# A change to a kernel

A Trainium2 kernel in Tile for eight cores. Each change is traced through the code before it is run; then its result is given, and at the end why.

## The inputs

From the reference program:

~~~python
D_MODEL = 2048
BATCH = 1
SEQ = 256
DEPTH = 1
PLE_DIM = 256
D_CONV = D_MODEL // 2
CONV_K = 3
D_REC = D_MODEL // 2
HG_HEAD_DIM = 128
HG_HEADS = D_REC // HG_HEAD_DIM
HG_VDIM = D_REC // HG_HEADS
CHUNK = 64
EPS = 1e-6
LB_FLOOR = 1e-30
IN_SPLITS = [D_CONV, D_CONV, D_CONV, D_CONV,
             D_REC, D_REC, D_REC, D_REC,
             D_MODEL, D_MODEL]
IN_COLS = sum(IN_SPLITS)
kernel_name = "hybrid_shortconv_hgrn2_gated_merge"
_drawn_inputs = setup_float32
def setup_float32(seed: int = 0) -> dict:
    key = jax.random.key(0)
    ks = jax.random.split(key, 16)
    f32 = jnp.float32
    nrm = lambda k, shp: jax.random.normal(k, shp, f32)
    return {
        "x": nrm(ks[0], (BATCH, SEQ, D_MODEL)),
        "p": nrm(ks[1], (DEPTH, BATCH, SEQ, PLE_DIM)),
        "norm_mix_g": 1.0 + 0.02 * nrm(ks[2], (DEPTH, D_MODEL)),
        "w_in": nrm(ks[3], (DEPTH, D_MODEL, IN_COLS)) * D_MODEL ** -0.5,
        "conv_w": nrm(ks[4], (DEPTH, CONV_K, D_CONV)) * CONV_K ** -0.5,
        "lb_param": 0.1 * nrm(ks[5], (DEPTH, D_REC)),
        "hg_norm_g": 1.0 + 0.02 * nrm(ks[6], (DEPTH, D_REC)),
        "w_a_out": nrm(ks[7], (DEPTH, D_CONV, D_MODEL)) * D_CONV ** -0.5,
        "w_b_out": nrm(ks[8], (DEPTH, D_REC, D_MODEL)) * D_REC ** -0.5,
        "w_o": nrm(ks[9], (DEPTH, D_MODEL, D_MODEL)) * D_MODEL ** -0.5,
        "ple_norm_g": 1.0 + 0.02 * nrm(ks[10], (DEPTH, D_MODEL)),
        "w_ple_gate": nrm(ks[11], (DEPTH, D_MODEL, D_MODEL)) * D_MODEL ** -0.5,
        "w_ple_proj": nrm(ks[12], (DEPTH, PLE_DIM, D_MODEL)) * PLE_DIM ** -0.5,
        "final_norm_g": 1.0 + 0.02 * nrm(ks[13], (D_MODEL,)),
    }
def setup_float32(seed=0):
    import zlib
    import numpy as np
    out = dict(_drawn_inputs(seed))
    spreads = {}
    factors = {'norm_mix_g': 4.066,
     'hg_norm_g': 64.0,
     'ple_norm_g': 64.0,
     'final_norm_g': 7.689,
     'p': 8.0,
     'w_ple_gate': 8.0,
     'w_ple_proj': 8.0}
    for name, (base, spread) in spreads.items():
        noise = np.random.default_rng([zlib.crc32(name.encode()), seed]).standard_normal(out[name].shape)
        drawn = base * np.exp(spread * noise) if base else spread * noise
        out[name] = __import__('jax').numpy.asarray(drawn.astype(out[name].dtype))
    for name, factor in factors.items():
        out[name] = (out[name] * factor).astype(out[name].dtype)
    return out
def setup_inputs():
    return {k: jnp.asarray(v).astype(jnp.bfloat16) for k, v in setup_float32(0).items()}
~~~

## The kernel

This version passes the check below.

~~~python
import ml_dtypes
import numpy as np
import concourse.bass as bass
from concourse import mybir
from concourse.kernels.custom_comms.operand import DstId, remote_transfer
from concourse.libnrt import PhysicalAddress, get_dma_mask_from_physical, logical_to_physical_core_id
FULL = ("core_a", "core_b", "hbm")
BF = mybir.dt.bfloat16
F32 = mybir.dt.float32
U8 = mybir.dt.uint8
ACTF = mybir.ActivationFunctionType
ALU = mybir.AluOpType
EPS = 1e-6
LEVELS = (0, 1, 2, 4, 8, 16, 32, 64)
def input_shard_spec():
    cols = (None, None, FULL)
    return {
        "w_a_out": cols,
        "w_b_out": cols,
        "w_o": cols,
        "w_ple_gate": cols,
        "w_ple_proj": cols,
        "conv_w": cols,
        "hg_norm_g": (None, FULL),
        "ple_norm_g": (None, FULL),
        "final_norm_g": (FULL,),
    }
def _constants():
    s = np.arange(128)[:, None]
    t = np.arange(128)[None, :]
    lev = np.full((128, 128), 255)
    for i, b in enumerate(LEVELS):
        if b == 0:
            mk = s == t
        else:
            mk = (s // (2 * b) == t // (2 * b)) & ((s // b) % 2 == 0) & ((t // b) % 2 == 1)
        lev[mk] = i
    return lev.astype(np.uint8)
def _engines(src, dst, taken, n):
    free = get_dma_mask_from_physical(src, dst) & ~taken
    mine = [e for e in range(16) if free >> e & 1][:n]
    assert len(mine) == n
    return sum(1 << e for e in mine)
def kernel(tc, ins, outs):
    nc = tc.nc
    out = outs[0]
    V, S, G, T, SP = nc.vector, nc.scalar, nc.gpsimd, nc.tensor, nc.sync
    masks_d = nc.inline_tensor(_constants(), name="hg_levels")
    ident_d = nc.inline_tensor(np.eye(128).astype(ml_dtypes.bfloat16), name="ident_bf")
    pid = SP.partition_id()
    with (
        tc.sbuf_pool(name="w", bufs=1) as wp,
        tc.sbuf_pool(name="act", bufs=1) as ap,
        tc.sbuf_pool(name="tmp", bufs=2) as tp,
        tc.psum_pool(name="ps", bufs=4) as pp,
    ):
        ya_all = ap.tile([128, 8, 256], BF, name="ya_all")
        yb_all = ap.tile([128, 8, 256], BF, name="yb_all")
        m_all = [ap.tile([128, 8, 2, 64], BF, name=f"m_all{h}") for h in range(4)]
        z_all = [ap.tile([128, 8, 2, 128], BF, name=f"z_all{h}") for h in range(2)]
        s_all = [ap.tile([128, 8, 1], F32, name=f"s_all{h}") for h in range(2)]
        cuts = (0, 144, 256)
        widths = (144, 112)
        o_all = [[ap.tile([128, 8, w // 2 + 1], F32, name=f"o_all{h}{n}") for n, w in enumerate(widths)] for h in range(2)]
        L = [ap.tile([128, 2, 256], F32 if i == 0 else BF, name=f"L{i}") for i in range(4)]
        shared = [*L, ya_all, yb_all, *m_all, *z_all, *s_all, *o_all[0], *o_all[1]]
        x0 = ins["x"][0]
        xtm = ap.tile([128, 2, 2048], BF, name="xtm")
        xv = x0.rearrange("(h p) d -> p h d", p=128)
        ident = wp.tile([128, 128], BF, name="ident")
        identf = wp.tile([128, 128], F32, name="identf")
        masks = wp.tile([128, len(LEVELS), 128], U8, name="masks")
        grow = ap.tile([16, 128], BF, name="grow")
        rows = ap.tile([32, 128], BF, name="rows")
        warm = ap.tile([128, 256], BF, name="warm")
        wact = ap.tile([128, 1], F32, name="wact")
        S.dma_start(out=grow[:], in_=ins["norm_mix_g"][0].rearrange("(a p) -> a p", p=128))
        S.dma_start(out=ident[:], in_=ident_d[:, :])
        V.memset(warm[:], 0.0)
        V.memset(rows[:], 0.0)
        S.activation(wact[:], warm[:, 0:1], ACTF.Sigmoid)
        wiv = ins["w_in"][0].rearrange("(a p) n -> p a n", p=128)
        def wtile():
            return wp.tile([128, 8, 256], BF, name="wt", tag="wt", bufs=4)
        def pair_cols(s0, s1):
            return pid * 128 + (pid % 2) * ((s1 - s0) * 1024 - 128) + s0 * 1024
        phases = [pair_cols(4, 5), pair_cols(6, 7), pair_cols(0, 2), pair_cols(1, 3), pid * 256 + 8192, pid * 256 + 10240]
        wt = []
        def load_w(i, gate=None):
            t = wtile()
            if gate is not None:
                V.tensor_copy(t[0:1, 0, 0:1], gate)
            a = 8 * (i % 2)
            SP.dma_start(out=t[:], in_=wiv[:, a:a + 8, bass.ds(phases[i // 2], 256)])
            wt.append(t)
        def load_rows(dst, src, gate=None):
            v = ins[src][0].rearrange("(a p) n -> p a n", p=128)
            if gate is not None:
                V.tensor_copy(dst[0:1, 0, 0:1], gate)
            SP.dma_start(out=dst, in_=v)
        def load_x(c):
            SP.dma_start(out=xtm[:, :, c * 512:(c + 1) * 512], in_=xv[:, :, c * 512:(c + 1) * 512])
        def load_w0(c):
            SP.dma_start(out=wt[c // 2][:, (c % 2) * 4:(c % 2) * 4 + 4, :],
                         in_=wiv[:, 4 * c:4 * c + 4, bass.ds(phases[0], 256)])
        wt += [wtile(), wtile()]
        load_x(0)
        load_w0(0)
        load_x(1)
        load_x(2)
        load_w0(1)
        load_x(3)
        load_w0(2)
        load_w0(3)
        for i in range(2, 4):
            load_w(i)
        lev = wp.tile([128, 128], U8, name="lev")
        g3row = wp.tile([1, 256], BF, name="g3row")
        SP.dma_start(out=lev[:], in_=masks_d[:, :])
        SP.dma_start(out=g3row[:], in_=ins["final_norm_g"][:].unsqueeze(0))
        SP.dma_start(out=rows[0:3, :], in_=ins["conv_w"][0])
        SP.dma_start(out=rows[3:4, :], in_=ins["hg_norm_g"][:, :])
        SP.dma_start(out=rows[4:6, :], in_=ins["ple_norm_g"][0].rearrange("(a p) -> a p", p=128))
        load_w(4)
        pt = ap.tile([128, 2, 256], BF, name="pt")
        w_pr = wp.tile([128, 2, 256], BF, name="w_pr")
        g3 = wp.tile([128, 256], BF, name="g3")
        xown = ap.tile([128, 2, 256], BF, name="xown")
        w_a = wp.tile([128, 8, 256], BF, name="w_a")
        w_b = wp.tile([128, 8, 256], BF, name="w_b")
        w_o = wp.tile([128, 16, 256], BF, name="w_o")
        w_g = wp.tile([128, 16, 256], BF, name="w_g")
        mhalf = wp.tile([128, 2], F32, name="mhalf")
        V.memset(mhalf[:], -0.5)
        ones_b = wp.tile([128, 128], BF, name="ones_b")
        V.memset(ones_b[:], 1.0)
        AT = ap.tile([128, 3, 128], BF, name="AT")
        V.memset(AT[:], 0.0)
        cu = ap.tile([128, 258], F32, name="cu")
        V.memset(cu[:, 0:2], 0.0)
        qbs = [ap.tile([128, 256], BF, name=f"qb{i}") for i in range(2)]
        kbs = [ap.tile([128, 256], BF, name=f"kb{i}") for i in range(2)]
        for t in (*qbs, *kbs):
            V.memset(t[:], 0.0)
        def psum(shape, dt=F32, tag="ps", bufs=4):
            return pp.tile(shape, dt, name=tag, tag=tag, bufs=bufs)
        with tc.collective(
            replica_groups=[list(range(8))], shared_outs=[t[:] for t in shared], sems=20
        ) as cc, tc.manual_schedule():
            sems = list(cc.sems)
            def gather(dst, src, pattern):
                sem = sems.pop(0)
                inc = cc.remote_dma_broadcast_einops(dst, src, remote_sem=sem, repeat=pattern)
                cc.wait_inc(sem, inc, acquire=[dst])
            def swap(dst, src, own_cols):
                sem = sems.pop(0)
                for arm in tc.SwitchCoreId([mybir.EngineType.Pool], n=128):
                    r = arm.logical % 8
                    taken, ts = 0, []
                    for d in range(2):
                        ph = logical_to_physical_core_id(arm.logical - r % 2 + d, 0, trn_type="TRN2")
                        pa = PhysicalAddress.from_phys(ph)
                        mask = _engines(arm.pa.phys, ph, taken, 8)
                        taken |= mask
                        ts.append(remote_transfer(dst_ids=[DstId(rid=pa.rid, pnc=pa.pnc)], dma_engine_mask=mask,
                                                  remote_sem=sem.sem, src=src[:, d, :], dst=dst[:, r % 2, :]))
                    cc.remote_dma_fused(ts)
                    if own_cols:
                        G.tensor_copy(xown[:], xtm[:, :, r * 256:(r + 1) * 256])
                cc.wait_inc(sem, 16, acquire=[dst])
            def rsqrt_mean(r, total, n):
                w = r.shape[1]
                V.tensor_scalar(r[:], total, 1.0 / n, EPS, ALU.mult, ALU.add)
                G.tensor_tensor(r[:], r[:], mhalf[:, 0:w], ALU.pow)
            def token_bcast(r, dst):
                for h in range(2):
                    T.matmul(dst[:, h * 128:(h + 1) * 128], r[:, h:h + 1].to_broadcast([128, 128]), identf[:],
                             start=True, stop=True)
            def cols(n):
                return slice(cuts[n], cuts[n + 1])
            wps = psum([128, 256], F32, tag="lv", bufs=2)
            def keep_warm(n):
                for _ in range(n):
                    T.matmul(wps[:], warm[:, 0:128], warm[:], start=True, stop=True)
            keep_warm(12)
            gp = psum([128, 16], BF, tag="tr", bufs=2)
            T.transpose(gp[:, 0:16], grow[:], ident[0:16, 0:16])
            gbf = wp.tile([128, 16], BF, name="gbf")
            V.tensor_copy(gbf[:], gp[:, 0:16])
            xT = ap.tile([128, 16, 256], BF, name="xT")
            sqp = ap.tile([128, 2, 4], F32, name="sqp")
            r1 = ap.tile([128, 2], F32, name="r1")
            rbc = ap.tile([128, 256], F32, name="rbc")
            def proj_part(ps, w, k0, k1, off):
                for k in range(k0, k1):
                    for d in range(2):
                        T.matmul(ps[d][:], w[:, k - off, d * 128:(d + 1) * 128], xT[:, k, :],
                                 start=(k == 0), stop=(k == 15))
            def x_chunk(c):
                for h in range(2):
                    junk = tp.tile([128, 512], BF, name="junk")
                    S.activation(junk[:], xtm[:, h, c * 512:(c + 1) * 512], ACTF.Square,
                                 accum_out=sqp[:, h, c:c + 1])
                tps = psum([128, 4, 256], BF, tag="tr", bufs=2)
                for kk in range(4):
                    for h in range(2):
                        T.transpose(tps[:, kk, h * 128:(h + 1) * 128],
                                    xtm[:, h, (4 * c + kk) * 128:(4 * c + kk + 1) * 128], ident[:])
                V.tensor_tensor(xT[:, 4 * c:4 * c + 4, :], tps[:],
                                gbf[:, 4 * c:4 * c + 4].unsqueeze(2).to_broadcast([128, 4, 256]), ALU.mult)
            ps = [psum([128, 256]) for _ in range(2)]
            G.tensor_copy(identf[:], ident[:])
            x_chunk(0)
            keep_warm(4)
            x_chunk(1)
            x_chunk(2)
            proj_part(ps, wt[0], 0, 4, 0)
            proj_part(ps, wt[0], 4, 8, 0)
            x_chunk(3)
            V.tensor_reduce(r1[:], sqp[:], mybir.AxisListType.X, ALU.add)
            rsqrt_mean(r1, r1[:], 2048)
            proj_part(ps, wt[1], 8, 12, 8)
            proj_part(ps, wt[1], 12, 16, 8)
            rps = psum([128, 256], F32, tag="tr", bufs=2)
            token_bcast(r1, rps)
            S.copy(rbc[:], rps[:])
            def f32t(name):
                return ap.tile([128, 256], F32, name=name)
            def scaled(ps, dst):
                V.tensor_tensor(dst, ps[:], rbc[:], ALU.mult)
            def pair_out(ps, i):
                u = tp.tile([128, 2, 256], L[i].dtype, name=f"u{i}")
                for d in range(2):
                    scaled(ps[d], u[:, d, :])
                swap(L[i][:], u, i == 0)
                return u
            u0 = pair_out(ps, 0)
            for i in range(len(LEVELS)):
                G.tensor_scalar(masks[:, i, :], lev[:], float(i), None, ALU.is_equal)
            load_w(5, gate=u0[0:1, 1, 0:1])
            SP.dma_start(out=pt[:], in_=ins["p"][0, 0].rearrange("(h p) d -> p h d", p=128))
            load_rows(w_pr[:], "w_ple_proj")
            load_w(6)
            load_w(7)
            load_rows(w_a[:], "w_a_out")
            load_w(8)
            load_rows(w_b[:], "w_b_out")
            load_w(9)
            load_w(10)
            Q, K, f, sq = f32t("Q"), f32t("K"), f32t("f"), f32t("sq")
            def level_mm(b):
                i = LEVELS.index(b) if b < 128 else len(LEVELS)
                qb, kb = qbs[i % 2], kbs[i % 2]
                if b == 0:
                    S.copy(qb[:], Q[:])
                    S.copy(kb[:], K[:])
                else:
                    def half(t, w):
                        return t[:].rearrange("p (n two b) -> p n two b", two=2, b=b)[:, :, w, :]
                    S.copy(half(qb, 1), half(Q, 1))
                    S.copy(half(kb, 0), half(K, 0))
                lp = psum([128, 2, 128], F32, tag="lv", bufs=2)
                yield
                if b < 128:
                    for tl in range(2):
                        sl = slice(tl * 128, tl * 128 + 128)
                        T.matmul(lp[:, tl, :], kb[:, sl], qb[:, sl], start=True, stop=True)
                    mk = masks[:, i, :].unsqueeze(1).to_broadcast([128, 2, 128])
                    V.copy_predicated(AT[:, 0:3:2, :], mk, lp[:])
                else:
                    T.matmul(lp[:, 0, :], kb[:, 0:128], qb[:, 128:256], start=True, stop=True)
                    V.tensor_copy(AT[:, 1, :], lp[:, 0, :])
            def hgrn():
                S.activation(f[:], L[0][:, 1, :], ACTF.Sigmoid)
                S.activation(sq[:], L[0][:, 0, :], ACTF.Sigmoid)
                S.activation(K[:], L[0][:, 1, :], ACTF.Sigmoid, scale=-1.0)
                V.tensor_tensor(Q[:], L[0][:, 0, :], sq[:], ALU.mult)
                V.tensor_scalar(f[:], f[:], 1e-30, None, ALU.add)
                pend = level_mm(0)
                next(pend)
                V.tensor_tensor(Q[:], Q[:], f[:], ALU.mult)
                Tb = f
                b = 1
                while True:
                    nxt = level_mm(b)
                    next(nxt)
                    if b < 128:
                        n = 128 // b
                        q4 = Q[:].rearrange("p (n two b) -> p n two b", two=2, b=b)
                        k4 = K[:].rearrange("p (n two b) -> p n two b", two=2, b=b)
                        tv = Tb[:].rearrange("p (n two) -> p n two", two=2)
                        V.tensor_tensor(q4[:, :, 1, :], q4[:, :, 1, :],
                                        tv[:, :, 0].unsqueeze(2).to_broadcast([128, n, b]), ALU.mult)
                        V.tensor_tensor(k4[:, :, 0, :], k4[:, :, 0, :],
                                        tv[:, :, 1].unsqueeze(2).to_broadcast([128, n, b]), ALU.mult)
                        if b < 64:
                            T2 = ap.tile([128, n], F32, name=f"T{2 * b}")
                            V.tensor_tensor(T2[:], tv[:, :, 0], tv[:, :, 1], ALU.mult)
                            Tb = T2
                    yield
                    for _ in pend:
                        pass
                    pend = nxt
                    if b == 128:
                        break
                    b *= 2
                yield
                for _ in pend:
                    pass
            hg = hgrn()
            def step(n=1):
                for _ in range(n):
                    next(hg, None)
            def phase(ph, between):
                ps = [psum([128, 256]) for _ in range(2)]
                for c in range(4):
                    proj_part(ps, wt[2 * ph + c // 2], 4 * c, 4 * c + 4, (c // 2) * 8)
                    for fn in between.get(c, ()):
                        fn()
                return ps
            gcol = wp.tile([128, 6], F32, name="gcol")
            def own_gains():
                rp = psum([128, 32], BF, tag="tr", bufs=2)
                T.transpose(rp[:, 0:32], rows[:], ident[0:32, 0:32])
                V.tensor_copy(gcol[:], rp[:, 0:6])
            vv = ap.tile([128, 2, 128], BF, name="vv")
            sog = f32t("sog")
            def value_gate():
                S.activation(sog[:], L[1][:, 1, :], ACTF.Sigmoid)
            def value_transpose():
                vps = psum([128, 2, 128], BF, tag="tr", bufs=2)
                for h in range(2):
                    T.transpose(vps[:, h, :], L[1][:, 0, h * 128:(h + 1) * 128], ident[:])
                V.tensor_copy(vv[:], vps[:])
                V.scalar_tensor_tensor(sog[:], sog[:], gcol[:, 3:4], L[1][:, 1, :], ALU.mult, ALU.mult)
            cv = f32t("cv")
            sza = f32t("sza")
            ya = ap.tile([128, 256], BF, name="ya")
            def conv():
                V.tensor_tensor(cu[:, 2:258], L[2][:, 0, :], L[2][:, 1, :], ALU.mult)
                V.tensor_scalar(cv[:], cu[:, 2:258], gcol[:, 2:3], None, ALU.mult)
                V.scalar_tensor_tensor(cv[:], cu[:, 1:257], gcol[:, 1:2], cv[:], ALU.mult, ALU.add)
                V.scalar_tensor_tensor(cv[:], cu[:, 0:256], gcol[:, 0:1], cv[:], ALU.mult, ALU.add)
            def conv_out():
                S.activation(sza[:], L[3][:, 1, :], ACTF.Sigmoid)
                V.tensor_tensor(cv[:], cv[:], L[3][:, 0, :], ALU.mult)
                V.tensor_tensor(sza[:], sza[:], L[3][:, 1, :], ALU.mult)
                V.tensor_tensor(ya[:], cv[:], sza[:], ALU.mult)
                gather(ya_all[:], ya[:], "R p t -> S p R t")
            hst = {}
            def head_out():
                ops = psum([128, 256], F32, tag="lv", bufs=2)
                T.matmul(ops[:], vv[:, 0, :], AT[:, 0:2, :].rearrange("p a t -> p (a t)"), start=True, stop=False)
                T.matmul(ops[:, 128:256], vv[:, 1, :], AT[:, 2, :], start=False, stop=True)
                osq = ap.tile([128, 256], BF, name="osq")
                S.activation(osq[:], ops[:], ACTF.Square)
                hst.update(ops=ops, osq=osq)
            def head_stats():
                sps = psum([128, 2], F32, tag="tr", bufs=2)
                for h in range(2):
                    T.matmul(sps[:, h:h + 1], hst["osq"][:, h * 128:(h + 1) * 128], ones_b[:, 0:1],
                             start=True, stop=True)
                ro = ap.tile([128, 2], F32, name="ro")
                rsqrt_mean(ro, sps[:], 128)
                hst["ro"] = ro
            yb = ap.tile([128, 256], BF, name="yb")
            def head_norm():
                bps = psum([128, 256], F32, tag="tr", bufs=2)
                token_bcast(hst["ro"], bps)
                rst = f32t("rst")
                V.tensor_tensor(rst[:], bps[:], sog[:], ALU.mult)
                V.tensor_tensor(yb[:], hst["ops"][:], rst[:], ALU.mult)
                gather(yb_all[:], yb[:], "R p t -> S p R t")
            def load_wo(a, gate=None):
                v = ins["w_o"][0].rearrange("(a p) n -> p a n", p=128)
                if gate is not None:
                    V.tensor_copy(w_o[0:1, 8 * a, 0:1], gate)
                SP.dma_start(out=w_o[:, 8 * a:8 * a + 8, :], in_=v[:, 8 * a:8 * a + 8, :])
            xTo = ap.tile([128, 2, 256], F32, name="xTo")
            xTg = ap.tile([128, 2, 256], F32, name="xTg")
            def own_columns():
                xps = psum([128, 2, 256], BF, tag="tr", bufs=2)
                for c in range(2):
                    for h in range(2):
                        T.transpose(xps[:, c, h * 128:(h + 1) * 128], xown[:, h, c * 128:(c + 1) * 128], ident[:])
                S.copy(xTo[:], xps[:])
                for c in range(2):
                    S.activation(xTg[:, c, :], xTo[:, c, :], ACTF.Copy, scale=gcol[:, 4 + c:5 + c])
            def load_wg(q, gate):
                v = ins["w_ple_gate"][0].rearrange("(a p) n -> p a n", p=128)
                V.tensor_copy(w_g[0:1, 4 * q, 0:1], gate)
                SP.dma_start(out=w_g[:, 4 * q:4 * q + 4, :], in_=v[:, 4 * q:4 * q + 4, :])
            pair_out(phase(1, {}), 1)
            ps = phase(2, {0: (own_gains,), 1: (step,), 2: (step,), 3: (step,)})
            pair_out(ps, 2)
            ps = phase(3, {0: (step,), 1: (step,), 2: (step, value_gate), 3: (step, value_transpose)})
            u3 = pair_out(ps, 3)
            load_w(11, gate=u3[0:1, 1, 0:1])
            load_wo(0)
            sg = ap.tile([128, 2, 2, 256], F32, name="sg")
            psa = phase(4, {0: (step,), 1: (step,), 2: (step, conv), 3: (head_out,)})
            pT = ap.tile([128, 2, 256], BF, name="pT")
            def p_transpose():
                pps = psum([128, 2, 256], BF, tag="tr", bufs=2)
                for c in range(2):
                    for h in range(2):
                        T.transpose(pps[:, c, h * 128:(h + 1) * 128], pt[:, h, c * 128:(c + 1) * 128], ident[:])
                S.copy(pT[:], pps[:])
            def g3_bcast():
                gps = psum([128, 256], F32, tag="tr", bufs=2)
                T.matmul(gps[:], ones_b[0:1, :], g3row[:], start=True, stop=True)
                S.copy(g3[:], gps[:])
            def gate_a():
                for c in range(2):
                    scaled(psa[c], sg[:, 0, c, :])
                    S.activation(sg[:, 0, c, :], sg[:, 0, c, :], ACTF.Sigmoid)
            ps = phase(5, {0: (head_stats, conv_out, gate_a), 1: (head_norm,), 2: (own_columns, g3_bcast),
                           3: (p_transpose,)})
            load_wo(1, yb[0:1, 0:1])
            for q in range(3):
                load_wg(q, yb[0:1, 0:1])
            for c in range(2):
                scaled(ps[c], sg[:, 1, c, :])
                S.activation(sg[:, 1, c, :], sg[:, 1, c, :], ACTF.Sigmoid)
            ma = ap.tile([128, 4, 2, 64], F32, name="ma")
            def merge_a(q):
                pa = psum([128, 2, 64])
                for c in range(2):
                    for k in range(8):
                        T.matmul(pa[:, c, :], w_a[:, k, c * 128:(c + 1) * 128], ya_all[:, k, q * 64:q * 64 + 64],
                                 start=(k == 0), stop=(k == 7))
                V.tensor_tensor(ma[:, q], pa[:], sg[:, 0, :, q * 64:q * 64 + 64], ALU.mult)
            def merge_b(q):
                ts = slice(q * 64, q * 64 + 64)
                pb = psum([128, 2, 64])
                for c in range(2):
                    for k in range(8):
                        T.matmul(pb[:, c, :], w_b[:, k, c * 128:(c + 1) * 128], yb_all[:, k, ts],
                                 start=(k == 0), stop=(k == 7))
                mb = tp.tile([128, 2, 64], F32, name="mb")
                V.tensor_tensor(mb[:], pb[:], sg[:, 1, :, ts], ALU.mult)
                m = tp.tile([128, 2, 64], BF, name="m", bufs=4)
                V.tensor_tensor(m[:], ma[:, q], mb[:], ALU.add)
                gather(m_all[q][:], m[:], "R p c t -> S p R c t")
                return m
            merge_a(0)
            merge_a(1)
            merge_b(0)
            merge_a(2)
            merge_b(1)
            merge_a(3)
            merge_b(2)
            m = merge_b(3)
            load_wg(3, m[0:1, 0, 0:1])
            x2T = ap.tile([128, 2, 256], F32, name="x2T")
            x2t = ap.tile([128, 2, 256], F32, name="x2t")
            pj = ap.tile([128, 2, 256], F32, name="pj")
            r2 = [ap.tile([128, 1], F32, name=f"r2{h}") for h in range(2)]
            def out_quarter(q):
                h = q // 2
                ts = slice(q * 64, q * 64 + 64)
                ps = psum([128, 2, 64])
                for c in range(2):
                    for k in range(16):
                        T.matmul(ps[:, c, :], w_o[:, k, c * 128:(c + 1) * 128], m_all[q][:, k // 2, k % 2, :],
                                 start=(k == 0), stop=(k == 15))
                z = tp.tile([128, 2, 64], BF, name="z", bufs=4)
                for c in range(2):
                    V.scalar_tensor_tensor(z[:, c, :], ps[:, c, :], gcol[:, 4 + c:5 + c], xTg[:, c, ts],
                                           ALU.mult, ALU.add)
                gather(z_all[h][:, :, :, (q % 2) * 64:(q % 2) * 64 + 64], z[:], "R p c t -> S p R c t")
                V.tensor_tensor(x2T[:, :, ts], ps[:], xTo[:, :, ts], ALU.add)
            def residual_half(h):
                xt = psum([128, 2, 128], F32, tag="tr", bufs=2)
                for c in range(2):
                    T.transpose(xt[:, c, :], x2T[:, c, h * 128:(h + 1) * 128], identf[:])
                s2 = tp.tile([128, 1], F32, name="s2")
                j2 = tp.tile([128, 256], BF, name="j2")
                S.activation(j2[:], xt[:].rearrange("p c t -> p (c t)"), ACTF.Square, accum_out=s2[:])
                gather(s_all[h][:], s2[:], "R p o -> S p R o")
                S.copy(x2t[:, h, :], xt[:].rearrange("p c t -> p (c t)"))
            def r2_half(h):
                V.tensor_reduce(r2[h][:], s_all[h][:].rearrange("p r o -> p o r"), mybir.AxisListType.X, ALU.add)
                rsqrt_mean(r2[h], r2[h][:], 2048)
            def proj_p():
                for h in range(2):
                    ps = psum([128, 256])
                    for c in range(2):
                        T.matmul(ps[:], pT[:, c, h * 128:(h + 1) * 128], w_pr[:, c, :], start=(c == 0), stop=(c == 1))
                    S.copy(pj[:, h, :], ps[:])
            proj_p()
            out_quarter(0)
            out_quarter(1)
            out_quarter(2)
            residual_half(0)
            out_quarter(3)
            r2_half(0)
            gs = [{k: tp.tile([128, n], dt, name=k) for k, n, dt in
                   (("x3", 256, F32), ("gt", 256, F32), ("s3", 2, F32), ("r3", 1, F32))}
                  for _ in range(2)]
            zs = [[ap.tile([128, w // 2 + 1], F32, name=f"zs{h}{n}") for n, w in enumerate(widths)] for h in range(2)]
            def gate_mm(h, n, ps, k0, k1):
                for k in range(k0, k1):
                    T.matmul(ps[:], z_all[h][:, k // 2, k % 2, :], w_g[:, k, cols(n)],
                             start=(k == 0), stop=(k == 15))
            def gate_sig(h, n, ps):
                S.activation(gs[h]["gt"][:, cols(n)], ps[:], ACTF.Sigmoid, scale=r2[h][:])
            def gate_mul(h, n):
                g = gs[h]
                V.tensor_tensor(g["gt"][:, cols(n)], g["gt"][:, cols(n)], pj[:, h, cols(n)], ALU.mult)
            def gate_add(h, n):
                g = gs[h]
                V.tensor_tensor(g["x3"][:, cols(n)], g["gt"][:, cols(n)], x2t[:, h, cols(n)], ALU.add)
            def gate_z(h, n):
                g = gs[h]
                V.tensor_tensor(zs[h][n][:].bitcast(BF)[:, 0:widths[n]], g["x3"][:, cols(n)], g3[:, cols(n)], ALU.mult)
            def gate_sq(h, n):
                g = gs[h]
                j3 = tp.tile([128, 256], BF, name="j3")
                S.activation(j3[:, cols(n)], g["x3"][:, cols(n)], ACTF.Square, accum_out=zs[h][n][:, widths[n] // 2:widths[n] // 2 + 1])
            def gate_send(h, n):
                gather(o_all[h][n][:], zs[h][n][:], "R p d -> S p R d")
            def final_scale(h):
                r3 = gs[h]["r3"]
                s3 = gs[h]["s3"]
                for n, w in enumerate(widths):
                    V.tensor_reduce(s3[:, n:n + 1], o_all[h][n][:, :, w // 2:w // 2 + 1].rearrange("p r o -> p o r"),
                                    mybir.AxisListType.X, ALU.add)
                V.tensor_tensor(r3[:], s3[:, 0:1], s3[:, 1:2], ALU.add)
                rsqrt_mean(r3, r3[:], 2048)
            def gate_half(h, pa, pb):
                gate_sig(h, 0, pa)
                gate_mul(h, 0)
                if h == 0:
                    r2_half(1)
                gate_add(h, 0)
                gate_z(h, 0)
                gate_sig(h, 1, pb)
                gate_sq(h, 0)
                gate_send(h, 0)
                gate_mul(h, 1)
                gate_add(h, 1)
                gate_sq(h, 1)
                gate_z(h, 1)
                gate_send(h, 1)
            def final_store(h):
                of = tp.tile([128, 8, 256], BF, name="of")
                for i, (a, b) in enumerate(((0, 2), (2, 5), (5, 8))):
                    for n, w in enumerate(widths):
                        zv = o_all[h][n][:].bitcast(BF)
                        V.tensor_scalar(of[:, a:b, cols(n)], zv[:, a:b, 0:w], gs[h]["r3"][:], None, ALU.mult)
                    (S if i == 1 else SP).dma_start(
                        out=out[0, h * 128:(h + 1) * 128, a * 256:b * 256],
                        in_=of[:, a:b, :].rearrange("p r d -> p (r d)"))
            pss = [psum([128, cuts[n + 1] - cuts[n]]) for n in (0, 1, 0, 1)]
            gate_mm(0, 0, pss[0], 0, 12)
            residual_half(1)
            gate_mm(0, 0, pss[0], 12, 16)
            gate_mm(0, 1, pss[1], 0, 16)
            gate_half(0, pss[0], pss[1])
            gate_mm(1, 0, pss[2], 0, 16)
            gate_mm(1, 1, pss[3], 0, 16)
            gate_half(1, pss[2], pss[3])
            final_scale(0)
            final_store(0)
            final_scale(1)
            final_store(1)
~~~

## The check

Each version is built for the chip and then run in the instruction-level simulator with its race detector on. The run must end, and the outputs must be finite and agree with the reference within bounds. A version can fail by a data race, a semaphore race, a deadlock, NaN or inf, wrong values, a read of memory that it has not written, or a refusal by the build. The simulator fills memory that was never written with NaN and refuses most reads of bytes that still belong to an earlier tile. Tile gives a tile its slot at its first write; tiles of one tag take their slots in the order in which the code first writes them, while other ready work may be reordered; a deadlock over slots is found when the kernel is built.

## Change 1, to the kernel above

~~~diff
--- before.py
+++ after.py
@@ -130,6 +130,8 @@
         w_b = wp.tile([128, 8, 256], BF, name="w_b")
         w_o = wp.tile([128, 16, 256], BF, name="w_o")
         w_g = wp.tile([128, 16, 256], BF, name="w_g")
+        eps_t = wp.tile([128, 1], F32, name="eps_t")
+        V.memset(eps_t[:], EPS)
         mhalf = wp.tile([128, 2], F32, name="mhalf")
         V.memset(mhalf[:], -0.5)
         ones_b = wp.tile([128, 128], BF, name="ones_b")
@@ -187,6 +189,8 @@
             T.transpose(gp[:, 0:16], grow[:], ident[0:16, 0:16])
             gbf = wp.tile([128, 16], BF, name="gbf")
             V.tensor_copy(gbf[:], gp[:, 0:16])
+            gf = wp.tile([128, 16], F32, name="gf")
+            V.tensor_copy(gf[:], gp[:, 0:16])
             xT = ap.tile([128, 16, 256], BF, name="xT")
             sqp = ap.tile([128, 2, 4], F32, name="sqp")
             r1 = ap.tile([128, 2], F32, name="r1")
@@ -197,24 +201,27 @@
                         T.matmul(ps[d][:], w[:, k - off, d * 128:(d + 1) * 128], xT[:, k, :],
                                  start=(k == 0), stop=(k == 15))
             def x_chunk(c):
-                for h in range(2):
+                def square(c, h):
                     junk = tp.tile([128, 512], BF, name="junk")
                     S.activation(junk[:], xtm[:, h, c * 512:(c + 1) * 512], ACTF.Square,
                                  accum_out=sqp[:, h, c:c + 1])
+                square(c, 0)
                 tps = psum([128, 4, 256], BF, tag="tr", bufs=2)
                 for kk in range(4):
                     for h in range(2):
                         T.transpose(tps[:, kk, h * 128:(h + 1) * 128],
                                     xtm[:, h, (4 * c + kk) * 128:(4 * c + kk + 1) * 128], ident[:])
-                V.tensor_tensor(xT[:, 4 * c:4 * c + 4, :], tps[:],
-                                gbf[:, 4 * c:4 * c + 4].unsqueeze(2).to_broadcast([128, 4, 256]), ALU.mult)
+                V.tensor_tensor(xT[:, 4 * c:4 * c + 3, :], tps[:, 0:3, :],
+                                gbf[:, 4 * c:4 * c + 3].unsqueeze(2).to_broadcast([128, 3, 256]), ALU.mult)
+                S.activation(xT[:, 4 * c + 3, :], tps[:, 3, :], ACTF.Copy, scale=gf[:, 4 * c + 3:4 * c + 4])
+                square(c, 1)
             ps = [psum([128, 256]) for _ in range(2)]
             G.tensor_copy(identf[:], ident[:])
             x_chunk(0)
             keep_warm(4)
             x_chunk(1)
+            proj_part(ps, wt[0], 0, 4, 0)
             x_chunk(2)
-            proj_part(ps, wt[0], 0, 4, 0)
             proj_part(ps, wt[0], 4, 8, 0)
             x_chunk(3)
             V.tensor_reduce(r1[:], sqp[:], mybir.AxisListType.X, ALU.add)
@@ -417,7 +424,7 @@
             ps = phase(5, {0: (head_stats, conv_out, gate_a), 1: (head_norm,), 2: (own_columns, g3_bcast),
                            3: (p_transpose,)})
             load_wo(1, yb[0:1, 0:1])
-            for q in range(3):
+            for q in range(2):
                 load_wg(q, yb[0:1, 0:1])
             for c in range(2):
                 scaled(ps[c], sg[:, 1, c, :])
@@ -445,7 +452,8 @@
                 return m
             merge_a(0)
             merge_a(1)
-            merge_b(0)
+            m = merge_b(0)
+            load_wg(2, m[0:1, 0, 0:1])
             merge_a(2)
             merge_b(1)
             merge_a(3)
@@ -479,8 +487,9 @@
                 S.activation(j2[:], xt[:].rearrange("p c t -> p (c t)"), ACTF.Square, accum_out=s2[:])
                 gather(s_all[h][:], s2[:], "R p o -> S p R o")
                 S.copy(x2t[:, h, :], xt[:].rearrange("p c t -> p (c t)"))
-            def r2_half(h):
+            def r2_sum(h):
                 V.tensor_reduce(r2[h][:], s_all[h][:].rearrange("p r o -> p o r"), mybir.AxisListType.X, ALU.add)
+            def r2_pow(h):
                 rsqrt_mean(r2[h], r2[h][:], 2048)
             def proj_p():
                 for h in range(2):
@@ -494,9 +503,10 @@
             out_quarter(2)
             residual_half(0)
             out_quarter(3)
-            r2_half(0)
+            r2_sum(0)
+            r2_pow(0)
             gs = [{k: tp.tile([128, n], dt, name=k) for k, n, dt in
-                   (("x3", 256, F32), ("gt", 256, F32), ("s3", 2, F32), ("r3", 1, F32))}
+                   (("x3", 256, F32), ("gt", 256, F32), ("s3", 2, F32), ("r3", 1, F32), ("a3", 1, F32))}
                   for _ in range(2)]
             zs = [[ap.tile([128, w // 2 + 1], F32, name=f"zs{h}{n}") for n, w in enumerate(widths)] for h in range(2)]
             def gate_mm(h, n, ps, k0, k1):
@@ -520,48 +530,78 @@
                 S.activation(j3[:, cols(n)], g["x3"][:, cols(n)], ACTF.Square, accum_out=zs[h][n][:, widths[n] // 2:widths[n] // 2 + 1])
             def gate_send(h, n):
                 gather(o_all[h][n][:], zs[h][n][:], "R p d -> S p R d")
-            def final_scale(h):
-                r3 = gs[h]["r3"]
-                s3 = gs[h]["s3"]
+            def piece_sum(h, n):
+                w = widths[n]
+                V.tensor_reduce(gs[h]["s3"][:, n:n + 1], o_all[h][n][:, :, w // 2:w // 2 + 1].rearrange("p r o -> p o r"),
+                                mybir.AxisListType.X, ALU.add)
+            def part_mean(h):
+                V.tensor_scalar(gs[h]["a3"][:], gs[h]["s3"][:, 0:1], 1.0 / 2048, EPS, ALU.mult, ALU.add)
+            def scale_ranks(h, of, a, b, eng):
                 for n, w in enumerate(widths):
-                    V.tensor_reduce(s3[:, n:n + 1], o_all[h][n][:, :, w // 2:w // 2 + 1].rearrange("p r o -> p o r"),
-                                    mybir.AxisListType.X, ALU.add)
-                V.tensor_tensor(r3[:], s3[:, 0:1], s3[:, 1:2], ALU.add)
-                rsqrt_mean(r3, r3[:], 2048)
-            def gate_half(h, pa, pb):
-                gate_sig(h, 0, pa)
-                gate_mul(h, 0)
-                if h == 0:
-                    r2_half(1)
-                gate_add(h, 0)
-                gate_z(h, 0)
-                gate_sig(h, 1, pb)
-                gate_sq(h, 0)
-                gate_send(h, 0)
-                gate_mul(h, 1)
-                gate_add(h, 1)
-                gate_sq(h, 1)
-                gate_z(h, 1)
-                gate_send(h, 1)
-            def final_store(h):
-                of = tp.tile([128, 8, 256], BF, name="of")
-                for i, (a, b) in enumerate(((0, 2), (2, 5), (5, 8))):
-                    for n, w in enumerate(widths):
-                        zv = o_all[h][n][:].bitcast(BF)
-                        V.tensor_scalar(of[:, a:b, cols(n)], zv[:, a:b, 0:w], gs[h]["r3"][:], None, ALU.mult)
-                    (S if i == 1 else SP).dma_start(
-                        out=out[0, h * 128:(h + 1) * 128, a * 256:b * 256],
-                        in_=of[:, a:b, :].rearrange("p r d -> p (r d)"))
+                    zv = o_all[h][n][:].bitcast(BF)[:, a:b, 0:w]
+                    if eng is V:
+                        V.tensor_scalar(of[:, a:b, cols(n)], zv, gs[h]["r3"][:], None, ALU.mult)
+                    else:
+                        S.activation(of[:, a:b, cols(n)], zv, ACTF.Copy, scale=gs[h]["r3"][:])
+            def store_ranks(h, of, a, b, eng):
+                eng.dma_start(out=out[0, h * 128:(h + 1) * 128, a * 256:b * 256],
+                              in_=of[:, a:b, :].rearrange("p r d -> p (r d)"))
             pss = [psum([128, cuts[n + 1] - cuts[n]]) for n in (0, 1, 0, 1)]
             gate_mm(0, 0, pss[0], 0, 12)
             residual_half(1)
             gate_mm(0, 0, pss[0], 12, 16)
             gate_mm(0, 1, pss[1], 0, 16)
-            gate_half(0, pss[0], pss[1])
+            gate_sig(0, 0, pss[0])
+            gate_mul(0, 0)
+            r2_sum(1)
+            gate_add(0, 0)
+            r2_pow(1)
+            gate_sig(0, 1, pss[1])
+            gate_sq(0, 0)
+            gate_mul(0, 1)
+            gate_z(0, 0)
+            gate_send(0, 0)
+            gate_add(0, 1)
+            gate_sq(0, 1)
+            gate_z(0, 1)
+            gate_send(0, 1)
             gate_mm(1, 0, pss[2], 0, 16)
             gate_mm(1, 1, pss[3], 0, 16)
-            gate_half(1, pss[2], pss[3])
-            final_scale(0)
-            final_store(0)
-            final_scale(1)
-            final_store(1)
+            gate_sig(1, 0, pss[2])
+            gate_mul(1, 0)
+            gate_add(1, 0)
+            gate_z(1, 0)
+            gate_sig(1, 1, pss[3])
+            gate_sq(1, 0)
+            gate_send(1, 0)
+            gate_mul(1, 1)
+            gate_add(1, 1)
+            gate_sq(1, 1)
+            gate_z(1, 1)
+            gate_send(1, 1)
+            S.activation(wact[:], eps_t[:], ACTF.Sqrt)
+            piece_sum(0, 0)
+            part_mean(0)
+            piece_sum(0, 1)
+            g = gs[0]
+            V.tensor_scalar(g["r3"][:], g["s3"][:, 1:2], 1.0 / 2048, g["a3"][:], ALU.mult, ALU.add)
+            G.tensor_tensor(g["r3"][:], g["r3"][:], mhalf[:, 0:1], ALU.pow)
+            of0, of1 = [tp.tile([128, 8, 256], BF, name="of") for _ in range(2)]
+            scale_ranks(0, of0, 0, 2, V)
+            store_ranks(0, of0, 0, 2, SP)
+            piece_sum(1, 0)
+            part_mean(1)
+            scale_ranks(0, of0, 2, 5, V)
+            store_ranks(0, of0, 2, 5, SP)
+            g = gs[1]
+            S.activation(g["x3"][:, 0:8], o_all[1][1][:, :, widths[1] // 2], ACTF.Copy, accum_out=g["s3"][:, 1:2])
+            S.activation(g["s3"][:, 1:2], g["s3"][:, 1:2], ACTF.Sqrt, scale=1.0 / 2048, bias=g["a3"][:])
+            scale_ranks(0, of0, 5, 8, V)
+            store_ranks(0, of0, 5, 8, SP)
+            V.reciprocal(g["r3"][:], g["s3"][:, 1:2])
+            scale_ranks(1, of1, 0, 2, V)
+            store_ranks(1, of1, 0, 2, SP)
+            scale_ranks(1, of1, 5, 8, S)
+            scale_ranks(1, of1, 2, 5, V)
+            store_ranks(1, of1, 2, 5, SP)
+            store_ranks(1, of1, 5, 8, S)
~~~

### Trace

1. The hunks, in diff order.
 - `eps_t` [128,1] F32 in `wp`, memset to EPS.
 - `gf` [128,16] F32, copied from PSUM tile `gp` (tag "tr").
 - `x_chunk`: squares become `square(c, h)`, one before the transposes and one after. The drain of `tps` is split, V taking rows 0:3 and S row 3.
 - `proj_part(ps, wt[0], 0, 4, 0)` moves ahead of `x_chunk(2)`.
 - `load_wg(2, ...)` moves behind `merge_b(0)`, gated by its `m`.
 - `r2_half` splits into `r2_sum` and `r2_pow`.
 - `gs` gains `a3` [128,1] F32, tag "a3" in `tp`.
 - `final_scale`, `gate_half` and `final_store` are replaced by `piece_sum`, `part_mean`, `scale_ranks`, `store_ranks` and an unrolled order.
 - The tail adds Sqrt on S, a reciprocal on V, and tiles `of0`, `of1`.

2. `gf`. `V.tensor_copy(gf[:], gp[:, 0:16])` follows the transpose into `gp` and reads PSUM as bf16, which VectorE may do. `gp` takes one "tr" slot and `tps` of chunk 0 the other. Chunk 1 needs `gp` released, which now means after both copies. Those copies depend only on `grow`, `ident` and the transpose, so nothing circular forms.

3. Split drain of `tps`. The tile is 4*256*2 = 2048 bytes, exactly one bank. Can V and S read it together and collide? The Trainium skill's PSUM page makes even two reads in one bank x quadrant an error. Here both reads are of one tile, and Tile's bank tracker orders any same-bank pair of different engines within a tensor. The pair is serialised, and the next "tr" tile on its slot waits for both readers.

4. Coverage of `xT`. For c=0, V writes 0..2 and S writes 3. For c=2, V writes 8..10 and S 11. For c=3, V writes 12..14 and S 15. The scale columns `gf[:, 4c+3:4c+4]` are 3, 7, 11 and 15, inside 16. The in-shape `tps[:, 3, :]` is [128,256], and so is the out-shape. The broadcast is [128,3,256] against `tps[:, 0:3, :]`. The ACTIVATE takes a per-partition scale and computes the same product. All 16 rows are written before the matmuls that read them.

5. `square(c, 0)` and `square(c, 1)` write `sqp[:, 0, c]` and `sqp[:, 1, c]`; over c=0..3 that is all eight columns before `V.tensor_reduce(r1[:], sqp[:], ...)`. The `junk` tag has 2 slots and one engine as writer, in code order.

6. Earlier `proj_part(…, 0, 4, 0)`. It reads `xT` 0..3, from chunk 0, and `wt[0]` rows 0..3, loaded by `load_w0(0)`. Does an open accumulation group get its bits cleared by chunk 2's transposes? `ps[0]` and `ps[1]` are separate "ps" banks, while the transposes write "tr" banks, and the zero region is a single bank. start is at k=0 and stop at k=15 per bank, as needed. SP's loads wait for none of these matmuls.

7. `load_wg`. q=0,1 are gated by `yb`, q=2 by the `m` of `merge_b(0)`, and q=3 by the `m` of `merge_b(3)`. All 16 rows of `w_g` are loaded. The gate copy writes `w_g[0:1, 8, 0:1]` and the DMA overwrites it, a tracked write pair. `m` has 4 slots for 4 tiles, so no release is forced. Could SP, held on that gate, stall something `merge_b(0)` needs? `w_b`, `w_a` and both halves of `w_o` were issued earlier on SP. It does not.

8. Residual statistics. `r2_sum(1)` reads `s_all[1]`, whose gather was issued in `residual_half(1)` before it. `r2_pow(1)` puts a pow on G ahead of `gate_send(0, 0)`. Can eight cores block one another here? Every core issues its `s_all[1]` send earlier on Pool, and that send needs `out_quarter(2)` and `out_quarter(3)`. No core's s send waits on an o send, so the chain is acyclic. `gate_sig(1, …)`, the reader of `r2[1]`, comes later.

9. Gate order for h=0. `gate_sq(0,0)` writes `zs[0][0]` column 72 on S; `gate_z(0,0)` writes bf16 elements 0..143, which are floats 0..71. They are disjoint, and both precede `gate_send(0,0)`. For piece 1, elements 0..111 are floats 0..55 and the sum is float 56; add, sq, z, send follow in that order. `x3` is written by `gate_add` before either reader. For h=1 the order is unchanged. The semaphores come to 4 swaps + 2 + 4 + 4 + 2 + 4 = 20, equal to `sems=20`.

10. Final scale, h=0. `piece_sum(0,0)` writes `s3[:,0:1]`; `part_mean(0)` gives a3 = s/2048 + EPS; `piece_sum(0,1)` writes `s3[:,1:2]`. The tensor_scalar uses an immediate 1/2048 and pointer scalar a3, giving the whole mean with EPS once. The pow on G acts on SBUF only, with [128,1] operands. Its result `r3` is read afterwards by V through a tracked dependency.

11. Final scale, h=1. `S.activation(g["x3"][:, 0:8], o_all[1][1][:, :, 56], ACTF.Copy, accum_out=g["s3"][:, 1:2])`: the input is [128,8] F32, the eight ranks' sums at column 56 of 57. Does the throwaway output damage `x3`? Its last readers, `gate_sq(1,1)` and `gate_z(1,1)`, are earlier in code and tracked. `s3[:,0:1]` is `piece_sum(1,0)`'s. Sqrt then reads the accumulator result in place. The vector page of the Trainium skill warns that an accumulator result used straight after on the same engine is stale without a semaphore; here the value is a declared operand, so Tile places the wait. sqrt(s1/2048 + a3) followed by the reciprocal equals mean^-0.5. The argument is at least 1e-6, so no division by zero.

12. Activation sets. The warm-up Sqrt reads `eps_t`, written by its memset, after the last Sigmoid; Copy is in every set. The `wact` rewrite is on the same engine.

13. Stores. Ranks 0:2, 2:5 and 5:8 are scaled and stored for both halves, with widths 144 + 112 = 256. For `of1`, S fills 5:8 and V fills 2:5, disjoint, and each DMA reads only its filled ranks. S's strided SBUF input [128,3,w] is legal.

14. Slots. `a3`, `s3`, `r3`, `x3`, `gt` and `of` are each first written for half 0, then for half 1, two slots each. Growth is about 160 bytes per partition, on a total of roughly 164 KiB by tile sizes, far below 208 KiB.

15. Forecast: no fault was found. The riskiest new access is the V and S pair on the one-bank `tps`, closed by its being a single tile whose same-bank accesses Tile orders. Next is the in-place `s3[:, 1:2]` chain on S, closed by its explicit operands. The version is expected to agree with the reference.

Verdict before the run: it passes the check (chance of passing: 90 in 100).

### Result

The version passed the check.

## Why change 1 passed

A near version was refused by the build:

~~~text
ValueError: I-233 (InstTensorScalarPtr): ins[0], tensor 'tr_223', is in PSUM, which the Pool engine (nc.gpsimd) cannot read or write, and the compiler refuses it. Issue this instruction on nc.vector or nc.scalar, or give it a tensor in SBUF
~~~

From that version to this one:

~~~diff
--- before.py
+++ after.py
@@ -202,8 +202,9 @@
                                  start=(k == 0), stop=(k == 15))
             def x_chunk(c):
-                for h in range(2):
+                def square(c, h):
                     junk = tp.tile([128, 512], BF, name="junk")
                     S.activation(junk[:], xtm[:, h, c * 512:(c + 1) * 512], ACTF.Square,
                                  accum_out=sqp[:, h, c:c + 1])
+                square(c, 0)
                 tps = psum([128, 4, 256], BF, tag="tr", bufs=2)
                 for kk in range(4):
@@ -213,5 +214,6 @@
                 V.tensor_tensor(xT[:, 4 * c:4 * c + 3, :], tps[:, 0:3, :],
                                 gbf[:, 4 * c:4 * c + 3].unsqueeze(2).to_broadcast([128, 3, 256]), ALU.mult)
-                G.tensor_scalar(xT[:, 4 * c + 3, :], tps[:, 3, :], gf[:, 4 * c + 3:4 * c + 4], None, ALU.mult)
+                S.activation(xT[:, 4 * c + 3, :], tps[:, 3, :], ACTF.Copy, scale=gf[:, 4 * c + 3:4 * c + 4])
+                square(c, 1)
             ps = [psum([128, 256]) for _ in range(2)]
             G.tensor_copy(identf[:], ident[:])
~~~

The row-3 drain of `tps` could most easily have broken. `tps` comes from `psum([128, 4, 256], BF, tag="tr", bufs=2)`, so whichever engine drains it reads PSUM.

The near version issued `G.tensor_scalar(xT[:, 4 * c + 3, :], tps[:, 3, :], ...)`. The message names `ins[0]`, tensor `tr_223`, in PSUM, on the Pool engine; tag and opcode match that line. The rule stands in the message, and the PSUM page of the Trainium skill agrees.

This version issues `S.activation(xT[:, 4 * c + 3, :], tps[:, 3, :], ACTF.Copy, scale=gf[:, 4 * c + 3:4 * c + 4])`. ScalarE may read PSUM in bf16. The output is SBUF, and the scale is a [128,1] column that `V.tensor_copy(gf[:], gp[:, 0:16])` has written. V's `tps[:, 0:3, :]` and S's row 3 share one 2048-byte bank. They belong to one tile, so Tile orders the two engines.

The remaining Pool arithmetic in the new code is the pow on `r3` and `mhalf` (and `r2` inside `r2_pow`), all SBUF tiles. In the tail, Sqrt of `s1/2048 + a3` followed by `V.reciprocal` gives the same inverse root. The gathers and swaps still use 4 + 2 + 4 + 4 + 2 + 4 = 20 semaphores.

The trace in hindsight. The forecast was right. Steps 3 and 4 carried it: the shared bank is ordered, and V and S together fill all 16 rows of `xT`.

Step 6 is false in "SP's loads wait for none of these matmuls". Tag "wt" has 4 slots and `load_w(4)` is its fifth tile, so it takes the slot of `wt[0]` and waits for the matmuls that read it. No cycle forms: `wt[0]`, `wt[1]`, the x chunks and `load_w(2)`, `load_w(3)` are issued on SP before it.

The pass settles, for the simulator, the `tps` sharing, the `s3[:, 1:2]` chain on S and the slot order. The chip was not run.

To carry over. When part of a PSUM drain moves to another engine, check that this engine can access PSUM, that the bank it shares with the first reader is ordered, and that the split ranges still cover the whole destination.
